# A change to a kernel

A Trainium2 kernel in raw Bass. Each change is traced through the code before it is run; then its result is given, and at the end why.

## The inputs

From the reference program:

~~~python
D_MODEL = 2048
BATCH = 1
SEQ = 512
DEPTH = 1
HEAD_DIM = 128
ATTN_HEADS = 8
ATTN_KV_HEADS = 2
ATTN_WIDTH = ATTN_HEADS * HEAD_DIM
KV_WIDTH = ATTN_KV_HEADS * HEAD_DIM
DN_HEADS = 8
DN_KEY_DIM = 128
DN_VAL_DIM = 128
DN_KEY_WIDTH = DN_HEADS * DN_KEY_DIM
DN_VAL_WIDTH = DN_HEADS * DN_VAL_DIM
MIX_WIDTH = ATTN_WIDTH + DN_VAL_WIDTH
N_DIR = 2
DN_QKV_WIDTH = 2 * DN_KEY_WIDTH + DN_VAL_WIDTH
IN_WIDTH = ATTN_WIDTH + 2 * KV_WIDTH + DN_QKV_WIDTH + DN_VAL_WIDTH + 2 * N_DIR * DN_HEADS
SHORT_CONV = 3
FFN_CONV = 3
D_FF = 5632
GRID_W = 64
ROPE_THETA = 10000.0
Q_BLOCK = 128
DN_CHUNK = 64
NORM_EPS = 1e-6
N_MOD = 6
kernel_name = "hymba_axial_gqa_gated_deltanet_convffn_adaln"
_drawn_inputs = setup_inputs
def setup_inputs(seed: int = 0) -> dict:
    key = jax.random.key(seed)
    ks = jax.random.split(key, 17)
    f32 = jnp.float32
    nrm = lambda k_, shape, s: jax.random.normal(k_, shape, f32) * s
    x = jax.random.normal(ks[0], (BATCH, SEQ, D_MODEL), f32)
    c = jax.random.normal(ks[1], (BATCH, D_MODEL), f32)
    w_ada = nrm(ks[2], (DEPTH, D_MODEL, N_MOD * D_MODEL), D_MODEL ** -0.5)
    b_ada = nrm(ks[3], (DEPTH, N_MOD * D_MODEL), 0.02)
    w_in = nrm(ks[4], (DEPTH, D_MODEL, IN_WIDTH), D_MODEL ** -0.5)
    attn_q_norm = 1.0 + nrm(ks[5], (DEPTH, HEAD_DIM), 0.02)
    attn_k_norm = 1.0 + nrm(ks[6], (DEPTH, HEAD_DIM), 0.02)
    dn_conv_w = nrm(ks[7], (DEPTH, SHORT_CONV, DN_QKV_WIDTH), SHORT_CONV ** -0.5)
    dn_A_log = jnp.log(jax.random.uniform(ks[8], (DEPTH, N_DIR, DN_HEADS), f32, 1.0, 16.0))
    dt = jnp.exp(jax.random.uniform(ks[9], (DEPTH, N_DIR, DN_HEADS), f32,
                                    float(np.log(1e-3)), float(np.log(1e-1))))
    dn_dt_bias = dt + jnp.log(-jnp.expm1(-dt))
    dn_norm_w = 1.0 + nrm(ks[10], (DEPTH, DN_VAL_DIM), 0.02)
    w_out = nrm(ks[11], (DEPTH, MIX_WIDTH, D_MODEL), MIX_WIDTH ** -0.5)
    w_up = nrm(ks[12], (DEPTH, D_MODEL, 2 * D_FF), D_MODEL ** -0.5)
    w_ffn_conv = nrm(ks[13], (DEPTH, FFN_CONV, 2 * D_FF), FFN_CONV ** -0.5)
    b_ffn_conv = nrm(ks[14], (DEPTH, 2 * D_FF), 0.02)
    w_down = nrm(ks[15], (DEPTH, D_FF, D_MODEL), D_FF ** -0.5)
    final_norm = 1.0 + nrm(ks[16], (D_MODEL,), 0.02)
    return {"x": x, "c": c, "w_ada": w_ada, "b_ada": b_ada, "w_in": w_in,
            "attn_q_norm": attn_q_norm, "attn_k_norm": attn_k_norm, "dn_conv_w": dn_conv_w,
            "dn_A_log": dn_A_log, "dn_dt_bias": dn_dt_bias, "dn_norm_w": dn_norm_w,
            "w_out": w_out, "w_up": w_up, "w_ffn_conv": w_ffn_conv, "b_ffn_conv": b_ffn_conv,
            "w_down": w_down, "final_norm": final_norm}
def setup_inputs(seed=0):
    import zlib
    import numpy as np
    out = dict(_drawn_inputs(seed))
    spreads = {}
    factors = {'attn_q_norm': 8.0,
     'attn_k_norm': 8.0,
     'dn_norm_w': 7.012,
     'b_ffn_conv': 4.912,
     'final_norm': 2.906}
    for name, (base, spread) in spreads.items():
        noise = np.random.default_rng([zlib.crc32(name.encode()), seed]).standard_normal(out[name].shape)
        drawn = base * np.exp(spread * noise) if base else spread * noise
        out[name] = __import__('jax').numpy.asarray(drawn.astype(out[name].dtype))
    for name, factor in factors.items():
        out[name] = (out[name] * factor).astype(out[name].dtype)
    return out
~~~

## The kernel

This version passes the check below. Parts that the changes do not touch are left out, as marked.

~~~python
from contextlib import ExitStack
import concourse.bass as bass
from concourse import mybir
ALU = mybir.AluOpType
ACT = mybir.ActivationFunctionType
AX = mybir.AxisListType
F32 = mybir.dt.float32
F32R = mybir.dt.float32r
BF16 = mybir.dt.bfloat16
P = 128
S = 512
DM = 2048
KT = DM // P
NB = S // P
HEADS = 8
KV_HEADS = 2
DFF = 5632
FT = DFF // P
# ... lines 19 to 23 left out
UK = 8
ADA_W = 1024
ADA_SLOTS = 4
# ... lines 27 to 37 stand in the diff
C_N = C_PAR + 2 * LEVELS
SOFT_MAX = [2, 4, 8, 12]
# ... lines 40 to 43 left out
V_FB = V_FCONV + 264
V_N = V_FB + 88
PIECES = ((0, 4), (4, 8), (8, 12), (12, 14), (14, 16))
TURNED_ROWS = (3, 7, 11, 15)
def shape_constants(np):
# ... lines 49 to 55 left out
    for d, (upto, after) in enumerate(((p <= f, p > f), (p >= f, p < f))):
# ... lines 57 to 78 left out
        self.sem, self.per = sem, per
    def after(self, i, k=None):
        return self.sem, i * self.per + (self.per if k is None else k)
def build(nc, A, out):
    ctx = ExitStack()
    with ctx:
        def sb(name, shape, dt=F32, where=ctx):
            return where.enter_context(nc.sbuf_tensor(name, shape, dt))
        def sem(name):
            return ctx.enter_context(nc.semaphore(name))
# ... lines 89 to 92 left out
        x_feat = sb("x_feat", [P, KT, S], F32, for_float32)
# ... lines 94 to 100 left out
        cst = sb("cst_sb", [P, C_N])
        col = sb("col", [P, V_N])
        mod = sb("mod", [P, 6 * KT])
        cond = sb("cond", [P, KT])
        nrm = sb("nrm", [P, 3, NB])
        start = ExitStack()
        wba_hi = sb("wba_hi", [P, KT, 32], F32R, start)
# ... lines 108 to 124 stand in the diff
        T = sb("T", [P, 2, NB, P], F32, mixer)
        PTb = sb("PTb", [P, 4, NB, P], F32, mixer)
        XT = sb("XT", [P, NB, P], F32, mixer)
        Wc = sb("Wc", [P, NB, P // 2], F32, mixer)
        Zc = sb("Zc", [P, NB, P // 2], F32, mixer)
# ... lines 130 to 132 left out
        gcur = sb("gcur", [P, 4, NB, 2], F32, mixer)
# ... lines 134 to 137 left out
        two = lambda t: t.rearrange("p d b n -> p (d b n)")
        one = lambda t: t.rearrange("p b n -> p (b n)")
        EGf = EG[:].rearrange("p d n -> p (d n)")
        ktf, vtf, XTf, Wf, Zf = one(ktok[:]), one(vtok[:]), one(XT[:]), one(Wc[:]), one(Zc[:])
        tmpf = tmp[:].rearrange("p d n -> p (d n)")
        mixedf = mixed[:].rearrange("p t n -> p (t n)")
        CT, LTm = CL[:, 0], CL[:, 1]
        TT, kg = PTb[:, 0:2], PTb[:, 2:4]
        WT, kd = T, tmp[:].rearrange("p d (b n) -> p d b n", n=P)
        vh, st = vs[:, 0:2], vs[:, 2:4]
        qr = qr_t[:]
        prob = [tmp[:, 0, :], tmp[:, 1, :]]
        sqa, rotsin = vs[:].rearrange("p a n -> p (a n)"), XTf
# ... lines 151 to 157 stand in the diff
        LVL_COLS = ((0, 4 * P), (4 * P, LEVELS * P))
        lvl_f32 = [ktf[:, 0:4 * P], vtf[:, 0:3 * P]]
        hn_tmp = [tmp[:, 0, :], tmp[:, 1, :]]
# ... lines 161 to 181 left out
        pdt = ctx.enter_context(nc.psum_tensor("pd", [P, 6, S], F32))
        pd = [pdt[:, i, :] for i in range(6)]
        pd01 = pdt[:, 0:2, :].rearrange("p a n -> p (a n)")
        pd23 = pdt[:, 2:4, :].rearrange("p a n -> p (a n)")
        blocks = lambda t: t.rearrange("p (b n) -> p b n", n=P)
        alternate = lambda t, width: t.rearrange("p (m q r) -> p m q r", q=2, r=width)
# ... lines 188 to 201 stand in the diff
        ones = cst[:, C_ONE:C_ONE + P]
        rot = cst[:, C_ROT:C_ROT + P]
        cosT, sinT = cst[:, C_COS:C_COS + S], cst[:, C_SIN:C_SIN + S]
        eps1, eps128 = cst[:, C_EPS:C_EPS + 1], cst[:, C_EPS + 1:C_EPS + 2]
        w_in, w_out, w_up, w_down = A["w_in"][0], A["w_out"][0], A["w_up"][0], A["w_down"][0]
# ... lines 207 to 215 left out
        out_taken = signal("out_taken")
        up_taken = signal("up_taken")
# ... lines 218 to 226 stand in the diff
        ada_sum = signal("ada_sum")
        ada_out = signal("ada_out")
        block = ctx.enter_context(nc.Block())
        conv_step = signal("conv_step", 9)
        gcur_made = signal("gcur_made")
        gu_made = signal("gu_made", 2)
        gap_masked = signal("gap_masked")
# ... lines 234 to 251 left out
        silu_done = signal("silu_done", 4)
        sq_done = signal("sq_done", 3)
        eg_done = signal("eg_done")
        decay_done = signal("decay_done", 2 * NB)
# ... lines 256 to 286 left out
        cols_sum, cols_made, cond_made = signal("cols_sum"), signal("cols_made", 2), signal("cond_made")
        more_in, c_sum, x_turned = sem("more_in"), signal("c_sum"), signal("x_turned", KT)
        ba_split, ba_row_sum, ba_row_taken = signal("ba_split", 2), signal("ba_row_sum"), signal("ba_row_taken")
# ... lines 290 to 292 left out
        hn_full, hn_hi, hn_lo = signal("hn_full", KT), signal("hn_hi", KT), signal("hn_lo", KT)
        lvl_made, pads_made = signal("lvl_made", 2), signal("pads_made", 2)
# ... lines 295 to 311 left out
        scaled_v, scaled_a = signal("scaled_v"), signal("scaled_a")
        SCALE = float(P) ** -0.5
# ... lines 314 to 324 stand in the diff
                    sp.wait_ge(lo_made.sem, u - 1)
                sp.dma_start(raw[slot][:, 0:n_k, :], src.rearrange("(k p) n -> p k n", p=P)).then_inc(raw_in[slot], 16)
# ... lines 327 to 329 left out
            def first_unit(u):
                rows_of = lambda k0, k1: w_in[k0 * P:k1 * P, :]
                if u >= 9 and u % 3 != 1:
                    k0 = 12 if u == 9 else 14
                    src, dst = rows_of(k0, k0 + 2)[:, COL_KA:COL_KA + 4 * P], raw[u % 2][:].rearrange("p (k t) n -> p k (t n)", t=4)
                elif u < 9 and u % 3 < 2:
                    c0 = (COL_KA, COL_VA)[u % 3]
# ... lines 337 to 372 left out
            for b in range(NB):
                for i, scaled in enumerate((scaled_v, scaled_a)):
                    sp.wait_ge(scaled.sem, b + 1)
                    sp.dma_start(out[0, b * P:(b + 1) * P, i * half:(i + 1) * half], otok[:, b, i * half:(i + 1) * half]) \
                        .then_inc(stored, 16)
            sp.wait_ge(stored, 2 * 16 * NB)
        def at(t, i, width=S):
            return t[:, bass.ds(i * width, width)]
# ... lines 381 to 397 stand in the diff
            def ada_load(h, k, first=False):
                if not (first and k < 2):
                    pool.wait_ge(ada_step.sem, h * KT + k - 1)
                pool.dma_start(ada_w[k % 2][:], A["w_ada"][0, k * P:(k + 1) * P, bass.ds((4 + h) * ADA_W, ADA_W)]) \
# ... lines 402 to 427 left out
        def _(act):
            for dst, src in ((rows[0:96, 0, :], A["b_ada"][0].rearrange("(n p) -> n p", p=P)),
# ... lines 430 to 434 left out
                             (rows[0:128, 2, :], A["w_ffn_conv"][0].rearrange("t (n p) -> (t n) p", p=P)[0:128]),
                             (rows[0:128, 3, :], A["w_ffn_conv"][0].rearrange("t (n p) -> (t n) p", p=P)[128:256]),
                             (rows[0:8, 4, :], A["w_ffn_conv"][0].rearrange("t (n p) -> (t n) p", p=P)[256:264]),
                             (rows[8:96, 4, :], A["b_ffn_conv"][0].rearrange("(n p) -> n p", p=P))):
# ... lines 439 to 446 stand in the diff
                    act.wait_ge(unit_used.sem, 2 * q + slot - 1)
                nc.scalar.activation(w_hi[slot][:], raw[slot][:], ACT.Copy).then_inc(hi_made.sem, 1)
            def evacuate(h, t, first=False):
                act.wait_ge(unit_used.sem, HEAD0 + 10 * h + 2 * t + 2)
                if t < 3:
                    if not first:
                        act.wait_ge(conv_step.sem, 9 * h - 9 + 3 * (t + 1))
# ... lines 454 to 458 left out
            nc.scalar.activation(cond[:], pd[3][:, 0:KT], ACT.Silu).then_inc(cond_made.sem, 1)
# ... lines 460 to 462 left out
            nc.scalar.activation(gates[:, 1, :], pd[2][:, 16:32], ACT.Exp).then_inc(gates_made.sem, 1)
            act.wait_ge(x_loaded, 16 * NB)
            for b in range(NB):
                if b:
# ... lines 467 to 473 stand in the diff
            act.wait_ge(*x_rstd.after(0))
# ... lines 475 to 493 stand in the diff
                    split(u // 2, u % 2)
            act.wait_ge(unit_used.sem, 12)
            act.wait_ge(*pads_made.after(0))
            for t in range(6):
                dst = mixed[:, 12 + t, :] if t < 4 else pre[:, t - 4, 1:S + 1]
                nc.scalar.activation(dst, first_bank[t], ACT.Copy).then_inc(tile_taken.sem, 1)
                if t == 1:
# ... lines 501 to 506 stand in the diff
                    act.wait_ge(*kv_step.after(g - 1))
                nc.scalar.activation(sqa, mixed[:, 12 + g, :], ACT.Square).then_inc(kv_sq.sem, 1)
            def kv_norm(g):
                act.wait_ge(*kv_ss.after(g))
                nc.scalar.activation(sqa, pd[2], ACT.Ln, scale=1.0 / P, bias=eps1).then_inc(kv_rstd.sem, 1)
                act.wait_ge(*kv_rstd.after(g, 1))
                nc.scalar.activation(sqa, sqa, ACT.Exp, scale=-0.5).then_inc(kv_rstd.sem, 1)
                act.wait_ge(*v_tr.after(g))
                nc.scalar.activation(va[:, g, :], pd[3], ACT.Copy).then_inc(v_tok.sem, 1)
# ... lines 516 to 520 left out
            nc.scalar.activation(tmpf[:, 128:256], tmpf[:, 128:256], ACT.Exp, scale=-1.0).then_inc(gate_a.sem, 1)
# ... lines 522 to 543 left out
            def head(h, first=False, out=False):
                def s(j):
                    split(HEAD0 // 2 + 5 * (h + 1) + (j + 1) // 2, (j + 1) % 2)
                    if out and j:
                        take_sum(j - 1)
# ... lines 549 to 555 left out
                    act.wait_ge(*av_taken.after(h - 1))
                    halves(0)
# ... lines 558 to 581 stand in the diff
                    nc.scalar.activation(rstds[i], pd[bank], ACT.Ln, scale=scale, bias=eps).then_inc(ln_done.sem, 1)
# ... lines 583 to 588 stand in the diff
                    act.wait_ge(*tr_sum.after(h, i + 1))
                    nc.scalar.activation(to, bank, ACT.Copy).then_inc(tok_done.sem, 1)
# ... lines 591 to 734 left out
            nc.scalar.activation(nrm[:, 1, :], pd[0][:, 0:NB], ACT.Ln, scale=1.0 / DM, bias=eps1).then_inc(rstd_step.sem, 1)
            act.wait_ge(*rstd_step.after(1, 1))
            nc.scalar.activation(nrm[:, 2, :], nrm[:, 1, :], ACT.Exp, scale=-0.5).then_inc(rstd_step.sem, 1)
            act.wait_ge(*rstd_step.after(1))
            act.wait_ge(fin_taken.sem, KT)
            for b in range(NB):
                right = otok[:, b, DM // 2:DM]
                nc.scalar.activation(right, right, ACT.Identity, scale=nrm[:, 2, b:b + 1]).then_inc(scaled_a.sem, 1)
        @block.vector
        def _(dve):
            V = nc.vector
            def low(q, slot):
                dve.wait_ge(hi_made.sem, 2 * q + slot + 1)
                V.tensor_tensor(w_lo[slot][:], raw[slot][:], w_hi[slot][:].bitcast(F32), ALU.subtract).then_inc(lo_made.sem, 1)
# ... lines 749 to 764 stand in the diff
                dve.wait_ge(*first_sum.after(j))
                V.tensor_tensor(mod[:, k0:k1], pd[5][:, 0:n], col[:, V_BADA + k0:V_BADA + k1], ALU.add)
                V.scalar_tensor_tensor(mod[:, 16 + k0:16 + k1], pd[5][:, n:2 * n], 1.0, col[:, V_BADA + 16 + k0:V_BADA + 16 + k1],
                                       ALU.add, ALU.add).then_inc(first_out.sem, 1)
            def ada_one(h, k):
                w = ada_w[k % 2][:]
                dve.wait_ge(ada_in[k % 2], 16 * (8 * h + k // 2 + 1))
                if k == 0:
                    V.tensor_scalar(ada_acc[:], w, cond[:, k:k + 1], None, ALU.mult).then_inc(ada_step.sem, 1)
                else:
                    dve.wait_ge(ada_step.sem, KT * h + k)
                    V.scalar_tensor_tensor(ada_acc[:], w, cond[:, k:k + 1], ada_acc[:], ALU.mult, ALU.add).then_inc(ada_step.sem, 1)
            def ada_columns(h):
# ... lines 778 to 797 stand in the diff
                    if k in lows[j]:
                        low(lows[j][k] // 2, lows[j][k] % 2)
# ... lines 800 to 805 left out
                for m in range(k0, k1):
# ... lines 807 to 815 stand in the diff
            four = lambda t: t.rearrange("p (b n) -> p b n", n=16)
            t_x, t_b, log_x, log_b = (tmpf[:, i * 64:(i + 1) * 64] for i in range(4))
# ... lines 818 to 824 left out
            V.scalar_tensor_tensor(flat(1), t_x, 0.0, log_x, ALU.max, ALU.add).then_inc(gate_v.sem, 1)
            dve.wait_ge(*gate_v.after(0, 3))
            V.scalar_tensor_tensor(four(flat(1)), four(flat(1)), -1.0, gates[:, 1, :].unsqueeze(1).broadcast_to([P, NB, 16]),
                                   ALU.mult, ALU.mult).then_inc(gate_v.sem, 1)
# ... lines 829 to 833 left out
            def kv_rotated(g):
                dve.wait_ge(*kv_rot.after(g))
                V.tensor_tensor(rotsin, pd[1], sinT, ALU.mult).then_inc(kv_step.sem, 1)
                V.tensor_tensor(ka[:, g, :], ka[:, g, :], cosT, ALU.mult).then_inc(kv_step.sem, 1)
                dve.wait_ge(*kv_step.after(g, 3))
                V.tensor_tensor(ka[:, g, :], ka[:, g, :], rotsin, ALU.add).then_inc(kv_step.sem, 1)
# ... lines 840 to 845 left out
            V.tensor_tensor(t_x, t_b, pd[5][:, 64:128], ALU.add).then_inc(gate_v.sem, 1)
            V.tensor_scalar(flat(3), flat(3), -1.0, None, ALU.mult).then_inc(gate_v.sem, 1)
            low(8, 0)
            kv_scaled(1)
# ... lines 850 to 855 stand in the diff
            def low_halves(g):
                for t in OUT_TILES[g]:
                    dve.wait_ge(*mx_hi.after(0, 8 * g + 1 + OUT_TILES[g].index(t)))
                    V.tensor_tensor(act_lo[:, t, :], mixed[:, t, :], act_hi[:, t, :].bitcast(F32), ALU.subtract) \
                        .then_inc(mx_lo.sem, 1)
            def head(h, first=False, out=False):
                def s(j):
                    low(HEAD0 // 2 + 5 * (h + 1) + (j + 1) // 2, (j + 1) % 2)
# ... lines 864 to 873 left out
                for d in range(2):
                    V.tensor_tensor(CL[:, d], cst[:, C_CUM + d * P:C_CUM + (d + 1) * P].unsqueeze(1).broadcast_to([P, NB, P]),
                                    gcur[:, 1, :, d].unsqueeze(2).broadcast_to([P, NB, P]), ALU.mult).then_inc(gu_made.sem, 1)
                for part, tile in enumerate((8, 0, 16)):
                    dve.wait_ge(tile_taken.sem, 4 + 5 * h + part + 1)
                    w = [col[:, bass.ds(V_CONV + 24 * j + tile + h, 1)] for j in range(TAPS)]
                    V.tensor_scalar(act3[:, part, :], pre[:, part, 0:S], w[0], None, ALU.mult).then_inc(conv_step.sem, 1)
                    for j in (1, 2):
                        dve.wait_ge(*conv_step.after(h, 3 * part + j))
                        V.scalar_tensor_tensor(act3[:, part, :], pre[:, part, j:j + S], w[j], act3[:, part, :],
                                               ALU.mult, ALU.add).then_inc(conv_step.sem, 1)
                    if part == 0:
# ... lines 886 to 898 stand in the diff
                    V.tensor_tensor(act3[:, i, :], act3[:, i, :], tmp[:, i, :], ALU.mult).then_inc(norm_made.sem, 1)
                dve.wait_ge(*rstd_made.after(h))
                V.scalar_tensor_tensor(qr, at(mixedf, h), col[:, V_QN:V_QN + 1], sqa, ALU.mult, ALU.mult) \
                    .then_inc(norm_made.sem, 1)
                dve.wait_ge(*decay_done.after(h))
                V.tensor_tensor(one(CT), one(DD[:, 0]), one(DD[:, 1]), ALU.add).then_inc(decay_added.sem, 1)
                dve.wait_ge(*decay_added.after(h))
                dve.wait_ge(*g_sum.after(h))
                V.tensor_tensor(one(CT), pd[5], one(CT), ALU.mult).then_inc(lower_made.sem, 1)
                dve.wait_ge(*rot_sum.after(h))
                V.tensor_tensor(rotsin, pd[4], sinT, ALU.mult).then_inc(rot_scaled.sem, 1)
                V.tensor_tensor(qr, qr, cosT, ALU.mult).then_inc(rope_step.sem, 1)
                dve.wait_ge(*rot_scaled.after(h))
                dve.wait_ge(*rope_step.after(h, 1))
                V.tensor_tensor(qr, qr, rotsin, ALU.add).then_inc(rope_step.sem, 1)
# ... lines 914 to 932 left out
                def level(n):
                    dve.wait_ge(*a_sum.after(h, n))
                    for d in range(2):
                        part = alternate(Tf[d], 1 << n)[:, :, d]
# ... lines 937 to 1065 left out
            def chunk(c, last=False):
                base = MLP0 // 2 + MLP_PER // 2 * c
                with dve.Fori(0, FC) as f:
                    n = FC * c + f
                    pair = base + 2 * f
                    def convolve(part):
                        w = [col[:, bass.ds(V_FCONV + 2 * FT * j + part * FT + n, 1)] for j in range(TAPS)]
                        bias = col[:, bass.ds(V_FB + part * FT + n, 1)]
# ... lines 1074 to 1122 left out
        def _(pe):
            M, TR = pe.matmul, pe.transpose
# ... lines 1125 to 1134 left out
            def part(q, slot, ks, bank, n_k=UK, k0=None, hi=act_hi, lo=act_lo, ready=None):
                k0 = slot * UK if k0 is None else k0
# ... lines 1137 to 1164 left out
            pe.wait_ge(consts_in, 16)
# ... lines 1166 to 1169 left out
            for i, n in enumerate((115, 72, 128, 128, 96)):
                bank, c0 = (0, at_col) if i < 4 else (1, at_col - 443)
# ... lines 1172 to 1175 left out
            M(pd[2][:, 0:32], ones[0:1, :], arow, start=True, stop=True).then_inc(gate_row_sum.sem, 1)
            def ada_sums(h):
                pe.wait_ge(*ada_step.after(h))
                for i in range(8):
# ... lines 1180 to 1198 stand in the diff
            for m in range(KT):
                if m >= 4:
                    pe.wait_ge(*x_turned.after(0, m - 3))
# ... lines 1202 to 1205 left out
            pe.wait_ge(*x_turned.after(0))
            def first_unit(u, k0, k1, end=True):
# ... lines 1208 to 1212 left out
                for k in range(k0, k1):
                    pe.wait_ge(*hn_lo.after(0, k + 1))
# ... lines 1215 to 1228 left out
            for j in range(3):
                k0, k1 = PIECES[j]
# ... lines 1231 to 1260 left out
            def early(unit):
                t, slot = divmod(unit - HEAD0, 2)
# ... lines 1263 to 1292 left out
            def head(h, g, first=False, out=False):
                def run(a, b):
                    if not out:
                        stream(h + 1, a, b)
                        return
                    if a < UK:
                        return
                    if a == UK:
                        pe.wait_ge(*mx_lo.after(0, 8))
                        a = 0
                    while a < b:
                        m, k = divmod(a, UK)
                        end = min(b - m * UK, UK)
                        if k == 0 and m >= 2:
                            pe.wait_ge(sums_taken.sem, m - 1)
                        elif k == 0:
                            pe.wait_ge(tile_taken.sem, 4 + 5 * HEADS)
                        out_part(0, OUT0 // 2 + m // 2, m % 2, range(k, end))
                        a = m * UK + end
                blk = lambda t, b: t[:, b * P:(b + 1) * P]
                run(0, 8)
                if not first:
                    ada_sums(h - 1)
                pe.wait_ge(*gu_made.after(h))
# ... lines 1317 to 1331 stand in the diff
                pe.wait_ge(*ln_done.after(h))
                pe.wait_ge(*norm_made.after(h, 1))
                for b in range(NB):
                    ins = M(blk(pd[5], b), blk(k_f, b), blk(k_f, b), start=True, stop=True)
                ins.then_inc(g_sum.sem, 1)
                pe.wait_ge(*norm_made.after(h, 2))
                for b in range(NB):
                    ins = M(blk(pd[3], b), blk(k_f, b), blk(q_f, b), start=True, stop=True)
                ins.then_inc(qk_sum.sem, 1)
                pe.wait_ge(*norm_made.after(h, 3))
                if not first:
# ... lines 1343 to 1349 stand in the diff
                    ins.then_inc(tr_sum.sem, 1)
                run(20, 24)
                def scores(b):
                    if b >= 2:
                        pe.wait_ge(*p_exp.after(h, b - 1))
                    M(pd[4 if b % 2 else 1], blk(qr, b), ka[:, g, :], start=True, stop=True).then_inc(sc_sum.sem, 1)
# ... lines 1356 to 1422 left out
                for d in range(2):
                    for b in range(NB):
                        ins = M(blk(pd[2 + d], b), kg[:, d, b, :], TT[:, d, b, :], start=True, stop=True)
                ins.then_inc(wt_sum.sem, 1)
                run(64, 66)
                pe.wait_ge(*wt_taken.after(h))
# ... lines 1429 to 1435 stand in the diff
                        for d, cc in enumerate(at_block):
                            pe.wait_ge(*state_made.after(h, 2 * (c - 1) + d + 1))
                            M(blk(pd[d], cc), WT[:, d, cc, :], st[:, d, :], start=False, stop=True, skip_group_check=True) \
# ... lines 1439 to 1445 stand in the diff
                            M(pd[2 + d][:, 0:P], kd[:, d, cc, :], vh[:, d, :], start=True, stop=True).then_inc(s_sum.sem, 1)
                    for d, cc in enumerate(at_block):
                        ins = M(blk(pd[4], cc), vh[:, d, :], DD[:, d, cc, :], start=c == 0 and d == 0, stop=True,
# ... lines 1449 to 1456 stand in the diff
            with pe.Fori(1, HEADS // 2) as h:
                head(h, 0)
            with pe.Fori(HEADS // 2, HEADS - 1) as h:
# ... lines 1460 to 1462 left out
            for m in range(10, KT):
                pe.wait_ge(sums_taken.sem, m - 1)
                out_part(0, (OUT0 + m) // 2, m % 2, range(UK))
                if m == 10:
                    pe.wait_ge(*mix_step.after(HEADS - 1))
# ... lines 1468 to 1540 left out
~~~

## The check

Each version is built for the chip and then run in the instruction-level simulator with its race detector on. The run must end, and the outputs must be finite and agree with the reference within bounds. A version can fail by a data race, a semaphore race, a deadlock, NaN or inf, wrong values, a read of memory that it has not written, or a refusal by the build. The simulator fills memory that was never written with NaN and refuses most reads of bytes that still belong to an earlier tile. The race detector takes semaphore waits and drains, with what follows from them, as order. Queue order serves between TensorE's matmuls and transposes, except in the row-tile case below; on another engine it does not order a compute instruction's write after an earlier compute instruction's read, whatever the distance. It also counts as data races, when nothing orders them, two engines on one PSUM bank and 32-partition quadrant, reads included; two matmuls from different row tiles of one tiling mode into one bank and quadrant; and two Pool instructions in which different Q7 cores both read or both write the same 16 partitions, the cores being counted from each operand's start partition. A wait on an engine's compute instruction covers its earlier compute instructions. Most reads of SBUF or PSUM bytes last written under another tensor's name are refused, padding included.

## Change 1, to the kernel above

~~~diff
--- before.py
+++ after.py
@@ -27,11 +27,11 @@
 ADA_LATER = 8
 COL_QA, COL_KA, COL_VA = 0, 1024, 1280
 COL_Q, COL_K, COL_V, COL_Z, COL_BA = 1536, 2560, 3584, 4608, 5632
-C_ID, C_ONE, C_ROT = 0, 128, 256
-C_CUM, C_REST = 384, 640
-C_MQ = 896
-C_COS, C_SIN = 1152, 1664
-C_EPS = 2176
+C_ID, C_ONE, C_EPS, C_ROT = 0, 128, 256, 258
+C_FIRST = C_ROT
+C_CUM, C_REST = 386, 642
+C_MQ = 898
+C_COS, C_SIN = 1154, 1666
 C_ZERO = 2178
 C_PAR = 2180
 LEVELS = 7
@@ -108,17 +108,17 @@
         wba_lo = sb("wba_lo", [P, KT, 32], F32R, start)
         start.close()
         mixer = ExitStack()
-        ka = sb("ka", [P, KV_HEADS, S], F32, mixer)
+        ktok = sb("ktok", [P, NB, P], F32, mixer)
+        vtok = sb("vtok", [P, NB, P], F32, mixer)
         va = sb("va", [P, KV_HEADS, S], F32, mixer)
         mixed = sb("mixed", [P, 2 * HEADS, S], F32, mixer)
         ada_w = [sb(f"ada_w{i}", [P, ADA_W], F32, mixer) for i in range(2)]
         ada_acc = sb("ada_acc", [P, ADA_W], F32, mixer)
         lvl = sb("lvl", [P, LEVELS, P], BF16, mixer)
         pre = sb("pre", [P, 3, S + 2], F32, mixer)
+        ka = sb("ka", [P, KV_HEADS, S], F32, mixer)
         act3 = sb("act3", [P, 3, S], F32, mixer)
         tmp = sb("tmp", [P, 2, S], F32, mixer)
-        ktok = sb("ktok", [P, NB, P], F32, mixer)
-        vtok = sb("vtok", [P, NB, P], F32, mixer)
         DD = sb("DD", [P, 2, NB, P], F32, mixer)
         EG = sb("EG", [P, 2, S], F32, mixer)
         CL = sb("CL", [P, 2, NB, P], F32, mixer)
@@ -151,7 +151,8 @@
         PT = PTb[:].rearrange("p k b n -> p k (b n)")
         x_in = mixed[:].rearrange("p t n -> p (t n)").rearrange("p (b n) -> p b n", n=DM)
         wba = XTf.rearrange("p (k n) -> p k n", n=32)
-        ada_first = [two(DD[:]), EGf, two(CL[:]), two(T[:])]
+        summed_slots = [two(DD[:]), EGf, two(CL[:]), two(T[:]), act3[:, 0:2, :].rearrange("p t n -> p (t n)")]
+        turned_slots = [t[:].rearrange("p g n -> p (g n)") for t in (ka, va)]
         junk = two(PTb[:])
         rows = pre[:].rearrange("p t n -> p (t n)")[:, 0:6 * P].rearrange("p (t n) -> p t n", n=P)
         arow = vs[0:1, 0, 0:32]
@@ -188,14 +189,19 @@
         pairs = lambda t, width: t.rearrange("p (m r) -> p m r", r=width)
         zb, ab = pd[5][:, 0:S // 2], pd[5][:, S // 2:S]
         first_bank = [pw[0][:], pw[1][:], pd[0], pd[1], pd[2], pd[3]]
-        def first_rows(j):
-            return range(KT) if j == 0 else [k for k in range(KT) if k not in TURNED_ROWS]
+        summed_rows = [k for k in range(KT) if k not in TURNED_ROWS]
         def first_steps(j, k):
-            return sum(len(first_rows(i)) for i in range(j)) + list(first_rows(j)).index(k) + 1
+            return len(summed_rows) * j + summed_rows.index(k) + 1
+        def first_turns(j, k):
+            return len(TURNED_ROWS) * j + TURNED_ROWS.index(k) + 1
         def first_width(j):
             return (PIECES[j][1] - PIECES[j][0]) * P
         def first_slot(j, k):
-            return ada_first[k % 4][:, 0:2 * first_width(j)]
+            if k in TURNED_ROWS:
+                n = first_turns(j, k) - 1
+                return turned_slots[n % 2][:, 0:2 * first_width(j)], turned_in[n % 2], 16 * (n // 2 + 1)
+            n, slots = first_steps(j, k) - 1, len(summed_slots)
+            return summed_slots[n % slots][:, 0:2 * first_width(j)], summed_in[n % slots], 16 * (n // slots + 1)
         def first_accumulator(j):
             return (ada_acc[:], junk)[j % 2][:, 0:2 * first_width(j)]
         ident = cst[:, C_ID:C_ID + P]
@@ -218,9 +224,10 @@
         consts_in, x_loaded, rows_in, c_in = sem("consts_in"), sem("x_loaded"), sem("rows_in"), sem("c_in")
         x2_in, stored, ba_in, small_in = [sem(f"x2_in{i}") for i in range(X_SLOTS)], sem("stored"), sem("ba_in"), sem("small_in")
         lvl_in = [sem(f"lvl_in{i}") for i in range(2)]
-        ada_in0 = [sem(f"ada_first_in{i}") for i in range(4)]
         ada_in = [sem(f"ada_in{i}") for i in range(2)]
         q_in = sem("q_in")
+        summed_in = [sem(f"summed_in{i}") for i in range(len(summed_slots))]
+        turned_in = [sem(f"turned_in{i}") for i in range(2)]
         first_step, first_gemv = signal("first_step"), signal("first_gemv")
         first_sum, first_out = signal("first_sum"), signal("first_out")
         ada_step = signal("ada_step", KT)
@@ -314,11 +321,11 @@
         TAPS = 3
         @block.sync
         def _(sp):
-            sp.dma_start(cst[:, 0:2 * P], A["shape_constants"][:, 0:2 * P]).then_inc(consts_in, 16)
+            sp.dma_start(cst[:, 0:C_FIRST], A["shape_constants"][:, 0:C_FIRST]).then_inc(consts_in, 16)
             sp.dma_start(rows[0:16, 5, :], A["c"].rearrange("o (n p) -> (o n) p", p=P)).then_inc(c_in, 16)
             for b in range(NB):
                 sp.dma_start(x_in[:, b, :], A["x"][0, b * P:(b + 1) * P, :]).then_inc(x_loaded, 16)
-            sp.dma_start(cst[:, 2 * P:C_N], A["shape_constants"][:, 2 * P:C_N]).then_inc(more_in, 16)
+            sp.dma_start(cst[:, C_FIRST:C_N], A["shape_constants"][:, C_FIRST:C_N]).then_inc(more_in, 16)
             sp.dma_start(wba, w_in[:, COL_BA:COL_BA + 32].rearrange("(k p) n -> p k n", p=P)).then_inc(ba_in, 16)
             def load(slot, u, src, n_k, first=False):
                 if not first:
@@ -381,17 +388,15 @@
         @block.gpsimd
         def _(pool):
             for j, (k0, k1) in enumerate(PIECES):
-                width = first_width(j)
                 for k in range(KT):
-                    if (j, k) >= (0, 4):
-                        before = (j, k - 4) if k >= 4 else (j - 1, k + 12)
-                        if before[0] and before[1] in TURNED_ROWS:
-                            pool.wait_ge(first_gemv.sem, 4 * (before[0] - 1) + before[1] // 4 + 1)
-                        else:
-                            pool.wait_ge(first_step.sem, first_steps(*before))
+                    slot, landed, _ = first_slot(j, k)
+                    if k in TURNED_ROWS:
+                        if first_turns(j, k) > 2:
+                            pool.wait_ge(first_gemv.sem, first_turns(j, k) - 2)
+                    elif first_steps(j, k) > len(summed_slots):
+                        pool.wait_ge(first_step.sem, first_steps(j, k) - len(summed_slots))
                     rows_k = A["w_ada"][0, k * P:(k + 1) * P, 0:2 * DM].rearrange("p (s n) -> p s n", s=2)
-                    pool.dma_start(first_slot(j, k).rearrange("p (s n) -> p s n", s=2), rows_k[:, :, k0 * P:k1 * P]) \
-                        .then_inc(ada_in0[k % 4], 16)
+                    pool.dma_start(slot.rearrange("p (s n) -> p s n", s=2), rows_k[:, :, k0 * P:k1 * P]).then_inc(landed, 16)
             pool.wait_ge(*cols_made.after(0))
             nc.gpsimd.memset(pre[:, :, 0:1], 0.0).then_inc(pads_made.sem, 1)
             nc.gpsimd.memset(pre[:, :, S + 1:S + 2], 0.0).then_inc(pads_made.sem, 1)
@@ -439,8 +444,6 @@
                 act.dma_start(dst, src).then_inc(rows_in, 16)
             act.dma_start(arow[:, 0:16], A["dn_dt_bias"].rearrange("o d h -> o (d h)")).then_inc(small_in, 16)
             act.dma_start(arow[:, 16:32], A["dn_A_log"].rearrange("o d h -> o (d h)")).then_inc(small_in, 16)
-            for i, (c0, c1) in enumerate(LVL_COLS):
-                act.dma_start(lvl_f32[i], A["level_masks"][:, c0:c1]).then_inc(lvl_in[i], 16)
             def split(q, slot, ahead=True):
                 act.wait_ge(raw_in[slot], 16 * (q + 1))
                 if ahead:
@@ -467,7 +470,7 @@
                     act.wait_ge(*x_squared.after(0, b))
                 nc.scalar.activation(junk, x_in[:, b, :], ACT.Square, accum_out=nrm[:, 0, b:b + 1]).then_inc(x_squared.sem, 1)
             act.wait_ge(*x_squared.after(0))
-            act.wait_ge(more_in, 16)
+            act.wait_ge(consts_in, 16)
             nc.scalar.activation(nrm[:, 1, :], nrm[:, 0, :], ACT.Ln, scale=1.0 / DM, bias=eps1).then_inc(x_rstd.sem, 1)
             act.wait_ge(*x_rstd.after(0, 1))
             nc.scalar.activation(nrm[:, 2, :], nrm[:, 1, :], ACT.Exp, scale=-0.5).then_inc(x_rstd.sem, 1)
@@ -475,19 +478,23 @@
             for b in range(NB):
                 nc.scalar.activation(x_in[:, b, :], x_in[:, b, :], ACT.Identity, scale=nrm[:, 2, b:b + 1]) \
                     .then_inc(x_normed.sem, 1)
+            split(0, 0, ahead=False)
+            split(0, 1, ahead=False)
             for m in range(KT):
                 act.wait_ge(*xt_sum.after(0, m + 1))
                 nc.scalar.activation(x_feat[:, m, :], pd[m % 4], ACT.Copy).then_inc(x_turned.sem, 1)
             act.wait_ge(ba_in, 16)
             nc.scalar.activation(wba_hi[:], wba, ACT.Copy).then_inc(ba_split.sem, 1)
-            split(0, 0, ahead=False)
-            split(0, 1, ahead=False)
             act.wait_ge(*x_turned.after(0))
             for j, (k0, k1) in enumerate(PIECES):
                 act.wait_ge(*first_out.after(j))
                 for m in range(k0, k1):
                     nc.scalar.activation(act_hi[:, m, :], x_feat[:, m, :], ACT.Identity, scale=mod[:, 16 + m:17 + m],
                                          bias=mod[:, m:m + 1]).then_inc(hn_hi.sem, 1)
+                    if m >= 2:
+                        act.wait_ge(*hn_lo.after(0, m - 1))
+                    nc.scalar.activation(hn_tmp[m % 2], x_feat[:, m, :], ACT.Identity, scale=mod[:, 16 + m:17 + m],
+                                         bias=mod[:, m:m + 1]).then_inc(hn_full.sem, 1)
                 for u in ((2, 3, 4), (5, 6, 7), (8, 9, 10), (11,), (12,))[j]:
                     if u in (2, 5, 8, 10):
                         act.wait_ge(q_in, 16 * ((2, 5, 8, 10).index(u) + 1))
@@ -501,6 +508,8 @@
                     split(6, 1)
             act.wait_ge(*ba_row_sum.after(0))
             nc.scalar.activation(tmp[0:32, 0, :], pd[4][0:32, :], ACT.Copy).then_inc(ba_row_taken.sem, 1)
+            for i, (c0, c1) in enumerate(LVL_COLS):
+                act.dma_start(lvl_f32[i], A["level_masks"][:, c0:c1]).then_inc(lvl_in[i], 16)
             def kv_square(g):
                 act.wait_ge(tile_taken.sem, 6)
                 if g:
@@ -558,24 +567,19 @@
                 if not first:
                     act.wait_ge(*mix_step.after(h - 1, 1))
                 act.wait_ge(tile_taken.sem, 4 + 5 * h + 5)
-                for part, sq_to in ((0, tmp[:, 0, :]), (1, tmp[:, 1, :])):
+                nc.scalar.activation(sqa, at(mixedf, h), ACT.Square).then_inc(sq_done.sem, 1)
+                nc.scalar.activation(at(mixedf, HEADS + h), at(mixedf, HEADS + h), ACT.Silu).then_inc(silu_done.sem, 1)
+                for part in (0, 1, 2):
                     act.wait_ge(*conv_step.after(h, 3 * (part + 1)))
                     nc.scalar.activation(act3[:, part, :], act3[:, part, :], ACT.Silu).then_inc(silu_done.sem, 1)
-                    act.wait_ge(*silu_done.after(h, part + 1))
-                    nc.scalar.activation(sq_to, act3[:, part, :], ACT.Square).then_inc(sq_done.sem, 1)
-                nc.scalar.activation(sqa, at(mixedf, h), ACT.Square).then_inc(sq_done.sem, 1)
-                act.wait_ge(*conv_step.after(h))
-                nc.scalar.activation(act3[:, 2, :], act3[:, 2, :], ACT.Silu).then_inc(silu_done.sem, 1)
-                nc.scalar.activation(at(mixedf, HEADS + h), at(mixedf, HEADS + h), ACT.Silu).then_inc(silu_done.sem, 1)
+                    if part < 2:
+                        act.wait_ge(*silu_done.after(h, part + 2))
+                        nc.scalar.activation(tmp[:, part, :], act3[:, part, :], ACT.Square).then_inc(sq_done.sem, 1)
+                    if part == 1:
+                        s(1)
                 nc.scalar.preload_act_table_set(LOG_EXP)
                 act.wait_ge(*gc_sum.after(h))
                 nc.scalar.activation(EGf, pd01, ACT.Exp).then_inc(eg_done.sem, 1)
-                s(1)
-                act.wait_ge(*gap_masked.after(h))
-                for d in range(2):
-                    for b in range(NB):
-                        nc.scalar.activation(DD[:, d, b, :], DD[:, d, b, :], ACT.Exp, bias=gcur[:, 0, b, d:d + 1]) \
-                            .then_inc(decay_done.sem, 1)
                 rstds = (tmp[:, 0, :], tmp[:, 1, :], sqa)
                 for i, (bank, scale, eps) in enumerate(((3, 1.0, eps1), (5, float(P), eps128), (2, 1.0 / P, eps1))):
                     act.wait_ge(*ss_sum.after(h, i + 1))
@@ -583,6 +587,11 @@
                 for i, to in enumerate(rstds):
                     act.wait_ge(*ln_done.after(h, i + 1))
                     nc.scalar.activation(to, to, ACT.Exp, scale=-0.5).then_inc(rstd_made.sem, 1)
+                act.wait_ge(*gap_masked.after(h))
+                for d in range(2):
+                    for b in range(NB):
+                        nc.scalar.activation(DD[:, d, b, :], DD[:, d, b, :], ACT.Exp, bias=gcur[:, 0, b, d:d + 1]) \
+                            .then_inc(decay_done.sem, 1)
                 evacuate_next(0)
                 s(2)
                 for i, (to, bank) in enumerate(((ktf, pd[2]), (vtf, pd[0]))):
@@ -749,16 +758,17 @@
             def first_add(j, k):
                 acc = first_accumulator(j)
                 n = first_steps(j, k)
-                dve.wait_ge(ada_in0[k % 4], 16 * (4 * j + k // 4 + 1))
+                w, landed, value = first_slot(j, k)
+                dve.wait_ge(landed, value)
                 if k == 0:
                     if j == 1:
                         dve.wait_ge(*x_squared.after(0))
                     elif j >= 2:
                         dve.wait_ge(*first_sum.after(j - 2))
-                    V.tensor_scalar(acc, first_slot(j, k), cond[:, k:k + 1], None, ALU.mult).then_inc(first_step.sem, 1)
+                    V.tensor_scalar(acc, w, cond[:, k:k + 1], None, ALU.mult).then_inc(first_step.sem, 1)
                 else:
                     dve.wait_ge(first_step.sem, n - 1)
-                    V.scalar_tensor_tensor(acc, first_slot(j, k), cond[:, k:k + 1], acc, ALU.mult, ALU.add).then_inc(first_step.sem, 1)
+                    V.scalar_tensor_tensor(acc, w, cond[:, k:k + 1], acc, ALU.mult, ALU.add).then_inc(first_step.sem, 1)
             def first_columns(j):
                 k0, k1 = PIECES[j]
                 n = k1 - k0
@@ -778,20 +788,15 @@
                 dve.wait_ge(*ada_sum.after(h))
                 V.tensor_tensor(at(mod, h + 4, 8), pd[5][:, 0:8], at(col, h + 4, 8), ALU.add).then_inc(ada_out.sem, 1)
             def normed(m):
-                dve.wait_ge(*x_turned.after(0))
-                if m >= 2:
-                    dve.wait_ge(*hn_lo.after(0, m - 1))
-                V.tensor_scalar(hn_tmp[m % 2], x_feat[:, m, :], mod[:, 16 + m:17 + m], mod[:, m:m + 1], ALU.mult, ALU.add) \
-                    .then_inc(hn_full.sem, 1)
                 dve.wait_ge(*hn_hi.after(0, m + 1))
                 dve.wait_ge(*hn_full.after(0, m + 1))
                 V.tensor_tensor(act_lo[:, m, :], hn_tmp[m % 2], act_hi[:, m, :].bitcast(F32), ALU.subtract).then_inc(hn_lo.sem, 1)
             dve.wait_ge(*cond_made.after(0))
-            lows = ({12: 0, 14: 1}, {6: 2, 10: 3, 14: 4}, {6: 5, 10: 6, 14: 7}, {6: 8, 10: 9, 14: 10}, {10: 11})
+            lows = ({12: 0, 14: 1}, {6: 2, 10: 3, 14: 4}, {6: 5, 10: 6, 14: 7}, {8: 8, 12: 9, 14: 10}, {12: 11})
             for j, (k0, k1) in enumerate(PIECES):
-                for k in first_rows(j):
+                for k in summed_rows:
                     first_add(j, k)
-                    if j == 0 and k == 7:
+                    if j == 0 and k == 6:
                         dve.wait_ge(*cols_sum.after(0))
                         V.tensor_copy(col[:, 0:443], pd[0][:, 0:443]).then_inc(cols_made.sem, 1)
                         V.tensor_copy(col[:, 443:V_N], pd[1][:, 0:V_N - 443]).then_inc(cols_made.sem, 1)
@@ -807,9 +812,6 @@
                     normed(m)
             low(6, 0)
             low(6, 1)
-            for i, (c0, c1) in enumerate(LVL_COLS):
-                dve.wait_ge(lvl_in[i], 16)
-                V.tensor_copy(lvl[:].rearrange("p l n -> p (l n)")[:, c0:c1], lvl_f32[i]).then_inc(lvl_made.sem, 1)
             dve.wait_ge(*gates_made.after(0))
             dve.wait_ge(*ba_sum.after(0))
             dve.wait_ge(*hn_lo.after(0))
@@ -850,6 +852,9 @@
             low(8, 1)
             kv_rotated(1)
             low(9, 0)
+            for i, (c0, c1) in enumerate(LVL_COLS):
+                dve.wait_ge(lvl_in[i], 16)
+                V.tensor_copy(lvl[:].rearrange("p l n -> p (l n)")[:, c0:c1], lvl_f32[i]).then_inc(lvl_made.sem, 1)
             dve.wait_ge(*pads_made.after(0))
             dve.wait_ge(*gate_a.after(0))
             dve.wait_ge(*gate_v.after(0))
@@ -886,13 +891,13 @@
                         s(0)
                 if out:
                     low_halves(0)
+                s(1)
                 if not first:
                     ada_columns(h - 1)
                 dve.wait_ge(*eg_done.after(h))
                 gap_mask = cst[:, C_MQ:C_MQ + 2 * P].rearrange("p (d n) -> p d n", n=P).unsqueeze(2).broadcast_to([P, 2, NB, P])
                 V.tensor_tensor(DD[:], pdt[:, 0:2, :].rearrange("p d (b n) -> p d b n", n=P), gap_mask, ALU.subtract) \
                     .then_inc(gap_masked.sem, 1)
-                s(1)
                 ada_next(0)
                 for i in range(2):
                     dve.wait_ge(*rstd_made.after(h, i + 1))
@@ -1180,19 +1185,23 @@
                     ins = M(pd[5][:, i:i + 1], ada_acc[:, i * P:(i + 1) * P], ones[:, 0:1], start=True, stop=True)
                 ins.then_inc(ada_sum.sem, 1)
             def first_sums(j):
-                pe.wait_ge(first_step.sem, first_steps(j, first_rows(j)[-1]))
+                pe.wait_ge(first_step.sem, first_steps(j, summed_rows[-1]))
                 for i in range(2 * first_width(j) // P):
-                    ins = M(pd[5][:, i:i + 1], first_accumulator(j)[:, i * P:(i + 1) * P], ones[:, 0:1], start=j == 0, stop=True,
+                    ins = M(pd[5][:, i:i + 1], first_accumulator(j)[:, i * P:(i + 1) * P], ones[:, 0:1], start=False, stop=True,
                             skip_group_check=True)
                 ins.then_inc(first_sum.sem, 1)
             def first_turned(j, k):
-                pe.wait_ge(ada_in0[k % 4], 16 * (4 * j + k // 4 + 1))
-                if k == TURNED_ROWS[0]:
+                w, landed, value = first_slot(j, k)
+                pe.wait_ge(landed, value)
+                if j and k == TURNED_ROWS[0]:
                     pe.wait_ge(*first_out.after(j - 1))
                 for i in range(2 * first_width(j) // P):
-                    ins = M(pd[5][:, i:i + 1], first_slot(j, k)[:, i * P:(i + 1) * P], cond[:, k:k + 1],
+                    ins = M(pd[5][:, i:i + 1], w[:, i * P:(i + 1) * P], cond[:, k:k + 1],
                             start=k == TURNED_ROWS[0] and i == 0, stop=False, skip_group_check=True)
                 ins.then_inc(first_gemv.sem, 1)
+            pe.wait_ge(*cond_made.after(0))
+            for k in TURNED_ROWS:
+                first_turned(0, k)
             pe.wait_ge(*x_normed.after(0))
             pe.wait_ge(*gates_made.after(0))
             pe.wait_ge(*cols_made.after(0))
@@ -1317,15 +1326,15 @@
                 for d in range(2):
                     M(pd[d], ones, one(CL[:, d]), start=True, stop=True).then_inc(gc_sum.sem, 1)
                 run(8, 14)
-                pe.wait_ge(*sq_done.after(h, 1))
+                pe.wait_ge(*sq_done.after(h, 2))
                 M(pd[3], ones, tmp[:, 0, :], start=True, stop=True).then_inc(ss_sum.sem, 1)
                 if not first:
                     pe.wait_ge(*ada_out.after(h - 1))
-                pe.wait_ge(*sq_done.after(h, 2))
+                pe.wait_ge(*sq_done.after(h, 3))
                 M(pd[5], ones, tmp[:, 1, :], start=True, stop=True).then_inc(ss_sum.sem, 1)
                 if not first:
                     pe.wait_ge(*onorm.after(h - 1, 2))
-                pe.wait_ge(*sq_done.after(h, 3))
+                pe.wait_ge(*sq_done.after(h, 1))
                 M(pd[2], ones, sqa, start=True, stop=True).then_inc(ss_sum.sem, 1)
                 run(14, 20)
                 k_f, q_f, v_f = act3[:, 0, :], act3[:, 1, :], act3[:, 2, :]
@@ -1343,7 +1352,7 @@
                     pe.wait_ge(*mix_step.after(h - 1, 1))
                 M(pd[4], rot, qr, start=True, stop=True).then_inc(rot_sum.sem, 1)
                 pe.wait_ge(*gap_masked.after(h))
-                pe.wait_ge(*silu_done.after(h, 3))
+                pe.wait_ge(*silu_done.after(h))
                 for bank, t in ((pd[2], k_f), (pd[0], v_f)):
                     for b in range(NB):
                         ins = TR(blk(bank, b), blk(t, b), ident)
@@ -1429,7 +1438,7 @@
                 pe.wait_ge(*kd_made.after(h))
                 pe.wait_ge(*qd_made.after(h))
                 new_made = (vf_made, vb_made)
-                stops = ((66, 66, 68), (68, 69, 71), (71, 72, 74), (74, 75, 76))
+                stops = (69, 72, 75, 80)
                 for c in range(NB):
                     at_block = (c, NB - 1 - c)
                     if c:
@@ -1439,7 +1448,6 @@
                                 .then_inc(vn_sum.sem, 1)
                         for d, cc in enumerate(at_block):
                             M(blk(pd[4], cc), st[:, d, :], blk(EG[:, d, :], cc), start=False, stop=True, skip_group_check=True)
-                    run(stops[c][0], stops[c][1])
                     for d, cc in enumerate(at_block):
                         pe.wait_ge(*new_made[d].after(h, c + 1))
                         if c < NB - 1:
@@ -1449,8 +1457,7 @@
                                 skip_group_check=True)
                     if c == NB - 1:
                         ins.then_inc(o_sum.sem, 1)
-                    run(stops[c][1], stops[c][2])
-                run(76, 80)
+                    run(stops[c - 1] if c else 66, stops[c])
                 pe.wait_ge(*onorm.after(h, 1))
                 M(pd[2], ones, tmp[:, 0, :], start=True, stop=True).then_inc(sso_sum.sem, 1)
             head(0, 0, first=True)
~~~

### Trace

1. Hunks in order.
- Constants: `C_EPS` moves to 256, `C_ROT` to 258, and the tables to 386..1666. The first load is now `cst[:, 0:258]`.
- Layout: `ktok`/`vtok` take the old place of `ka`, and `ka` moves behind `pre`.
- Slots: five summed slots (one of them `act3`), two turned slots (`ka`, `va`), and semaphores `summed_in`, `turned_in`.
- Pool loads follow the new slots. The `lvl_f32` DMAs move after `ba_row_taken`.
- ScalarE: `more_in` becomes `consts_in`, `split(0,*)` moves earlier, and ScalarE now writes `hn_tmp`.
- Head: Square/Silu order, `s(1)`, the `DD` Exp and the `sq_done`/`silu_done` indices change.
- VectorE: `first_add`, `normed`, `lows`, the `lvl` copies and `s(1)` change.
- TensorE: `first_turned(0,k)` is added, `first_sums` uses `start=False`, and `stops` changes.

2. Constant offsets. 258+128=386, 386+256=642, 642+256=898, 898+256=1154, 1154+512=1666, 1666+512=2178=`C_ZERO`. Nothing overlaps. The two loads cover 0..258 and 258..`C_N`, so eps is in the first load. How `shape_constants` places values is left out.

3. Layout. `ktok`+`vtok` is 2048+2048 bytes, the size of `ka` (4096), so `va` stays put. `wba_hi` and `wba_lo` take 2048 each at that start and now lie under `ktok` and `vtok`. Could the level-mask DMA overwrite weights still in use? Its issue follows `act.wait_ge(*ba_row_sum.after(0))`, which comes after the TensorE sums that read them. VectorE reads only `ktf[:, 0:512]` and `vtf[:, 0:384]`, the parts that were loaded, under those names. The size total does not grow.

4. Summed slots. The summed rows are 0,1,2,4,5,6,8,9,10,12,13,14. For j=0, k=6, n=5 gives slot 0 and value 32, and the pool waits `first_step >= 1`. For j=1, k=0, n=12 gives slot 2, value 48 and wait 8. For j=4, k=14, n=59 gives slot 4, value 192 and wait 55. The step waited on belongs to the same slot, and its reader had already waited for the previous landing. No two DMAs in flight share a semaphore.

5. Turned slots. Rows 3,7,11,15 of j=0 take ka/16, va/16, ka/32, va/32. Row 11 waits `first_gemv >= 1`. Row (4,15) is turn 20: slot 1, value 160, wait 18. Both slots hold 1024 columns, equal to the widest piece. The later writes of `ka` and `va` follow TensorE work queued after these matmuls.

6. Can early `first_turned(0, 15)` hang? The pool must first load k=14, which waits `first_step >= 7`, namely row 8. VectorE stops after row 6 only for `cols_sum`, which TensorE has already issued. `low` of unit 0 comes at row 12 and needs ScalarE's `split(0,0)`, now before the transposes. `cond_made` precedes the x work on ScalarE. No cycle appears.

7. Bank `pd[5]`. Turned row 3, i=0 has `start=True`, which clears the written bits of the bank. The other columns then overwrite, and the later rows and `first_sums(0)` with `start=False` add. Each later piece restarts after `first_out`. The printed x transposes use `pd[m % 4]`, so the partial sum survives them.

8. `hn_tmp`. At m=2 ScalarE waits `hn_lo >= 1`, and at m=15 it waits 14, so the VectorE reader of m-2 is done. VectorE waits both `hn_hi` and `hn_full`. Its dropped `x_turned` wait has no reader left in `normed`. The `lows` keys 8, 12, 14 are all summed rows, and the units still run 0..11.

9. Head counters. `sq_done` 1 is `sqa`, 2 is tmp 0 and 3 is tmp 1; TensorE's three waits match. The q/k/v silus are `silu_done` 2..4, and `silu_done.after(h)` before `TR` covers v. Does the earlier write of `sqa` in head 0 race with `kv_scaled(1)`? Low (9,0) followed by s(0) at `HEAD0 // 2 + 5`, slot 1, fits `HEAD0`=8. ScalarE needs tile 9, whose evacuation waits `unit_used >= 18`. Unit 17 is `low(8, 1)`, queued after `kv_scaled(1)` on VectorE. The WAR is closed through TensorE.

10. `s(1)`. ScalarE's split of the third unit needs the first one used. TensorE does that in `run(0, 8)`, or in the out head in `run(8, 14)` after `mx_lo` 8, which VectorE produces before its own `s(1)`. Neither run stands behind `ada_out` or `eg_done`. The bank pair `pd01` is still read by ScalarE first and by VectorE after `eg_done`.

11. Scan. Progress before each `new_made` wait was 66, 69, 72, 75. The new loop has 66, 69, 72, 75 at the same points and ends at 80. Before `state_made` it is further along than before, within the same units. No new dependency arises.

12. Back to `more_in`. The old ScalarE line `act.wait_ge(more_in, 16)` preceded `x_rstd`, then `x_normed`, on which TensorE waits before its transposes. Through `x_turned`, `hn_hi` and the later sums, VectorE also inherited the landing of `cst[:, 256:C_N]`. The new line is `act.wait_ge(consts_in, 16)`, which covers only columns 0..257.

13. Who still reads columns from 258 up? TensorE reads `rot` in `M(pd[4], rot, qr, ...)`. VectorE reads `sinT`/`cosT` in `kv_rotated`, `C_CUM` in the `CL` build, and `C_MQ` in `gap_mask`. Does another printed wait name `more_in`? None does, and the diff adds none. The TensorE and VectorE stretches around gates and kv are partly left out, so an existing wait there cannot be excluded from the print.

14. Could another landing stand in? `ba_in` and `raw_in` belong to DMAs issued later from the same queue. The Trainium skill's DMA page ("DMA: Bandwidth & Descriptors") says that completion is not FIFO per issuing engine and that only the full increment means all the data has landed. So `ba_in >= 16` may not order the constants DMA before its readers. Elapsed time makes stale values improbable, but the detector asks for order.

15. Weighing. Slots, counters, `pd[5]` and the scan close. The one opening is the lost `more_in` order: a DMA write of `cst` from column 258 up against TensorE and VectorE reads that no printed wait orders. On the printed lines this is a data race on every schedule, first met at the kv rotation or gate sums. The doubt is a wait in an omitted line. The forecast is a data race, with moderate confidence.

Verdict before the run: it fails with a data race (chance of passing: 42 in 100).

### Result

The version passed the check. It also gave the right result on a Trainium2 chip.

## Why change 1 passed

A near version failed with a data race:

~~~text
RaceCondition: Single-core race (core 0)
WRITE(wba_hi) without proper synchronization with prior op WRITE(ka) that updates turned_in0 to 48, but this WRITE only waited on turned_in0 >= 32. The prior op is SDMA packets on SWDGE queue 0 (qPoolDynamic) engines 0,1,2,3,4,5,6,7,8,9,10,11,12,13,14,15 (#19 on engine 0).
Prior Instruction I-399 :  PL DMACopy wait:S[first_gemv]>=3 out=[dt.float32@ka_set:[[1024, 128], [512, 2], [1, 512]]] in=[dt.float32@in_w_ada_dram_set+4719104:[[12288, 128], [2048, 2], [1, 512]]] queue=qPoolDynamic mode=Copy oob_is_err=True cce_op=AluOpType.bypass single_packet=False ant_dge_precooked=False  update:S[turned_in0]+=16
[cut]
~~~

From that version to this one (the hunks that bear on the fault; 2 others are left out):

~~~diff
--- before.py
+++ after.py
@@ -109,5 +109,6 @@
         start.close()
         mixer = ExitStack()
-        ka = sb("ka", [P, KV_HEADS, S], F32, mixer)
+        ktok = sb("ktok", [P, NB, P], F32, mixer)
+        vtok = sb("vtok", [P, NB, P], F32, mixer)
         va = sb("va", [P, KV_HEADS, S], F32, mixer)
         mixed = sb("mixed", [P, 2 * HEADS, S], F32, mixer)
@@ -116,8 +117,7 @@
         lvl = sb("lvl", [P, LEVELS, P], BF16, mixer)
         pre = sb("pre", [P, 3, S + 2], F32, mixer)
+        ka = sb("ka", [P, KV_HEADS, S], F32, mixer)
         act3 = sb("act3", [P, 3, S], F32, mixer)
         tmp = sb("tmp", [P, 2, S], F32, mixer)
-        ktok = sb("ktok", [P, NB, P], F32, mixer)
-        vtok = sb("vtok", [P, NB, P], F32, mixer)
         DD = sb("DD", [P, 2, NB, P], F32, mixer)
         EG = sb("EG", [P, 2, S], F32, mixer)
@@ -500,6 +500,4 @@
                         act.wait_ge(q_in, 16 * ((2, 5, 8, 10).index(u) + 1))
                     split(u // 2, u % 2)
-            for i, (c0, c1) in enumerate(LVL_COLS):
-                act.dma_start(lvl_f32[i], A["level_masks"][:, c0:c1]).then_inc(lvl_in[i], 16)
             act.wait_ge(unit_used.sem, 12)
             act.wait_ge(*pads_made.after(0))
@@ -511,4 +509,6 @@
             act.wait_ge(*ba_row_sum.after(0))
             nc.scalar.activation(tmp[0:32, 0, :], pd[4][0:32, :], ACT.Copy).then_inc(ba_row_taken.sem, 1)
+            for i, (c0, c1) in enumerate(LVL_COLS):
+                act.dma_start(lvl_f32[i], A["level_masks"][:, c0:c1]).then_inc(lvl_in[i], 16)
             def kv_square(g):
                 act.wait_ge(tile_taken.sem, 6)
~~~

The risky part is turning `ka` into a landing buffer in `turned_slots` while the weights `wba_hi` and `wba_lo` are still needed. Each takes 16·32·4 = 2048 bytes, and `start.close()` gives those 4096 bytes to the first mixer tensors.

In the near version `ka` stood there. Its message names the Pool DMA into `ka` that brings `turned_in0` to 48. By `first_slot` that is the fifth turned load, j=1, k=3, with wait `first_gemv` >= 3. The DRAM offset agrees: 3·128·12288 + 512 = 4719104. ScalarE's write of `wba_hi` was ordered only after value 32, so nothing ordered the two writes.

Here `ktok` and `vtok` are placed first, and `ka` follows `pre`, so no turned load lands on the `wba` bytes. That layout is the protection.

It creates a second overlap. The level masks land in `ktf` and `vtf`, now over `wba_hi` and `wba_lo`. Their DMAs are therefore issued after `act.wait_ge(*ba_row_sum.after(0))`. A mask load at its old place on the `ktok` bytes is not run; it would likely race.

The rule comes from the message: an engine's write over bytes that another engine's DMA wrote needs a wait that covers the DMA. The chip run was also right.

The trace in hindsight. Step 15 went wrong, on the question that steps 12 and 13 opened. Step 12 rightly saw `act.wait_ge(consts_in, 16)` replace the `more_in` wait. Step 13 itself said a wait in the gate and kv stretches "cannot be excluded". Step 15 nevertheless called it "a data race on every schedule". A removed carrier is a question, and it was counted as a finding. The printed code never showed an unordered pair. The run reports no race on `cst`; where its order comes from is not shown.

Step 3 looked at the right bytes, and its mask-load closure is the second half of the real reason. It never asked why `ka` had moved. Step 5 names `ka` as a turned slot and step 3 puts `wba_hi` at its old start. Putting the two together shows the hazard and its remedy. The counts in steps 4, 5, 6 and 11 recompute correctly.

To carry over. When a buffer becomes an early DMA landing slot, work out whose bytes a closed allocation scope left under it, and do the same for the tensor that takes its old place. A wait dropped on one engine is a finding only when the reader's own waits are visible.
